# A change to a kernel

A Trainium2 kernel in Tile. Each change is traced through the code before it is run; then its result is given, and at the end why.

## The inputs

From the reference program:

~~~python
D_MODEL = 1024
BATCH = 1
SEQ = 1024
DEPTH = 1
DEC_BATCH = 8
DEC_SEQ = 1
PAST_LEN = 2048
PAGE_SIZE = 128
HEAD_DIM = 64
HEADS_PER_GROUP = 4
DIL_GROUPS = ((128, 1), (512, 4), (2048, 16))
N_HEADS_A = HEADS_PER_GROUP * len(DIL_GROUPS)
D_ATTN = N_HEADS_A * HEAD_DIM
D_GMLP = 512
GMLP_GROUPS = 4
GMLP_GROUP_DIM = D_GMLP // GMLP_GROUPS
CHUNK = 128
D_FF = 2816
N_ADA = 9
EPS = 1e-6
IN_SPLITS = (D_ATTN, 2 * D_ATTN, 3 * D_ATTN, 3 * D_ATTN + D_GMLP, 3 * D_ATTN + 2 * D_GMLP,
             3 * D_ATTN + 2 * D_GMLP + D_MODEL)
D_IN = 3 * D_ATTN + 2 * D_GMLP + 2 * D_MODEL
kernel_name = "hybrid_dilated_attn_gmlp_macaron_decode"
_first_inputs = setup_inputs
_narrow_inputs = setup_inputs
~~~

The reference program's inputs, by name, type and shape:

~~~text
x_prompt: float32 [1, 1024, 1024]
x_sample: float32 [8, 1, 1024]
c_prompt: float32 [1, 1024]
c_sample: float32 [8, 1024]
cache_kv_g0: float32 [1, 8, 128, 2, 4, 64]
cache_kv_g1: float32 [1, 8, 512, 2, 4, 64]
cache_kv_g2: float32 [1, 8, 2048, 2, 4, 64]
ada_w: float32 [1, 1024, 9216]
ada_b: float32 [1, 9216]
norm_g: float32 [1, 3, 1024]
ffn1_up: float32 [1, 1024, 5632]
ffn1_down: float32 [1, 2816, 1024]
w_in: float32 [1, 1024, 5376]
w_branch_a: float32 [1, 768, 1024]
w_branch_b: float32 [1, 512, 1024]
w_out: float32 [1, 1024, 1024]
v_ln_g: float32 [1, 512]
v_ln_b: float32 [1, 512]
w_spatial: float32 [1, 4, 128, 128]
b_spatial: float32 [1, 4, 128]
ffn2_up: float32 [1, 1024, 5632]
ffn2_down: float32 [1, 2816, 1024]
final_g: float32 [1024]
~~~

## The kernel

This version passes the check below. Parts that the changes do not touch are left out, as marked.

~~~python
from collections import deque
from contextlib import ExitStack
import numpy as np
import concourse.bass as bass
from concourse import mybir
from concourse._compat import with_exitstack
FT = mybir.dt.float32
FR = mybir.dt.float32r
AF = mybir.ActivationFunctionType
ALU = mybir.AluOpType
AX = mybir.AxisListType
D = 1024
# ... lines 13 to 15 left out
NT = NP + NS
# ... lines 17 to 19 left out
QW = 258
PW = 516
# ... lines 22 to 24 left out
COL = dict(q=0, k=768, v=1536, u=2304, vb=2816, ga=3328, gb=4352)
# ... lines 26 to 34 left out
    same = (i[None, :] // 64) == (i[:, None] // 64)
# ... lines 36 to 43 left out
class Wt:
    def __init__(self, hi, lo, wc):
        self.hi, self.lo, self.wc = hi, lo, wc
    def at(self, k, j):
        o = k * self.wc + j * 128
        return self.hi[:, o:o + 128], self.lo[:, o:o + 128]
@with_exitstack
def trunk(ctx: ExitStack, tc, a, o):
    nc = tc.nc
    P = 128
    PSUM = bass.MemoryType.PSUM
    mm_f = nc.tensor.matmul
    cpool = ctx.enter_context(tc.tile_pool(name="c", bufs=1))
    qp = ctx.enter_context(tc.tile_pool(name="q", bufs=16))
    rawp = ctx.enter_context(tc.tile_pool(name="raw", bufs=2))
    hip = ctx.enter_context(tc.tile_pool(name="hi", bufs=4))
    lop = ctx.enter_context(tc.tile_pool(name="lo", bufs=4))
    tp = ctx.enter_context(tc.tile_pool(name="t", bufs=7))
    sp = ctx.enter_context(tc.tile_pool(name="s", bufs=4))
    dp = ctx.enter_context(tc.tile_pool(name="d", bufs=1, space=bass.MemoryType.DRAM))
# ... lines 64 to 69 left out
    def qb(dt=FT, name="qb"):
        return qp.tile([P, 2064], dt, tag="q", name=nm(name))
    def four(t):
        return t.rearrange("p (k t) -> p k t", k=4)
    def rows2(t):
        return t.rearrange("p (k t) -> p k t", k=2)
    def tt(dt=FT):
        return tp.tile([P, PW], dt, tag="t", name=nm("t"))
    def two(t):
        return t[:, :PW].rearrange("p (q t) -> p q t", q=2)
    def ends(t, n=4):
        return t.rearrange("p k (q t) -> p k q t", q=2)[:, :, :, 256:]
    def small(n=8):
        return sp.tile([P, 8], FT, tag="s8", name=nm("s"), bufs=6)[:, :n]
    PSB = psp.tile([P, 8, 512], FT, name="PSB")
# ... lines 85 to 91 left out
        q.rotate(-1)
        return PSB[:, i:i + 2, :] if use == "two" else PSB[:, i, :]
    def ps_pt():
        return bank("pt")
    def ps_pv():
        return bank("pv")
    def ps_ms():
        return bank("ms")
# ... lines 100 to 106 stand in the diff
    dealing(**START)
    hi_q, lo_q, smp_q, ada_q = deque(), deque(), deque(), deque()
    pace = [2, 4]
    clock = [0]
    def step(q):
        while q:
            try:
                next(q[0])
# ... lines 115 to 118 left out
    def tick():
        beat[0] += 1
        for g in list(hi_q):
            try:
                next(g)
            except StopIteration:
                hi_q.remove(g)
        if beat[0] % pace[0] == 0:
            step(lo_q)
        if beat[0] % pace[1] == 1:
            step(smp_q)
        step(ada_q)
# ... lines 131 to 134 left out
    for g in range(3):
        n = (LS[g] - 1) * 512
        for b in range(NS):
# ... lines 138 to 143 left out
            for i in range(parts):
                w = rows // parts
                copies.append((t[i * w:(i + 1) * w], s[i * w:(i + 1) * w]))
    def pump_copy():
        if copies:
            t, s = copies.popleft()
            nc.sync.dma_start(t, s)
    slabs, ops = [], []
    def add_slab(src, nk, cols, nw):
        ids = []
        for j in range(nw):
            ids.append(len(ops))
# ... lines 156 to 162 stand in the diff
    marks = deque()
    def open_stretch():
        st["upto"], st["last"] = marks.popleft()
        fill_loads()
    def fill_loads():
        while st["load"] < min(st["upto"], st["free"] + 2):
            i = st["load"]
            sl = slabs[i]
            raw = rawp.tile([P, 2048], FT, tag="raw", name=nm("raw"))
            nc.sync.dma_start(raw[:, :sl["nk"] * sl["cols"]].rearrange("p (k c) -> p k c", k=sl["nk"]), sl["src"])
            raws[i] = raw
            born[i] = clock[0]
            st["load"] += 1
    def advance():
        i, s = ops[st["op"]]
        sl = slabs[i]
        raw = raws[i]
# ... lines 180 to 182 left out
        hi = hip.tile([P, 1024], FR, tag="hi", name=nm("hi"))
        lo = lop.tile([P, 1024], FR, tag="lo", name=nm("lo"))
        v = raw[:, :nk * cols].rearrange("p (k c) -> p k c", k=nk)[:, :, s * wc:(s + 1) * wc]
        h3 = hi[:, :n].rearrange("p (k c) -> p k c", k=nk)
        l3 = lo[:, :n].rearrange("p (k c) -> p k c", k=nk)
        nc.scalar.activation(h3, v, AF.Copy)
        nc.vector.tensor_tensor(l3, v, h3.bitcast(FT), op=ALU.subtract)
        wts_[st["op"]] = Wt(hi, lo, wc)
        st["op"] += 1
        sl["left"] -= 1
        if not sl["left"]:
            del raws[i]
            st["free"] += 1
            fill_loads()
    def pump():
# ... lines 198 to 204 stand in the diff
        while st["op"] <= i:
            advance()
        return wts_[i]
    def mm_chunk(w, j, K, act, c):
        ps = bank("mm")[:, :QW]
        wt = get_wt(w)
        for k in range(K):
            wh, wl = wt.at(k, j)
# ... lines 213 to 216 left out
            if k in (2, 5) and k < K - 1:
                tick()
        return ps
    def mm_pair(w, j, K, act, p, qs=(0, 1)):
        ps = bank("two")[:, :, :QW]
        wt = get_wt(w)
        for k in range(K):
            wh, wl = wt.at(k, j)
            ah, al = act(k, p)
            for q in qs:
                h, l = ah[:, q * QW:(q + 1) * QW], al[:, q * QW:(q + 1) * QW]
                mm_f(ps[:, q, :], wh, h, start=(k == 0), stop=False)
                mm_f(ps[:, q, :], wh, l, start=False, stop=False)
                mm_f(ps[:, q, :], wl, h, start=False, stop=(k == K - 1))
# ... lines 231 to 247 stand in the diff
        nc.sync.dma_start(t, ada_w[:, half * 4:half * 4 + 4, grp * 512:(grp + 1) * 512])
        return t
    ada0, xin, XT = {}, {}, {}
    def load_ada0(grp, *halves):
        for half in halves or (0, 1):
            ada0[grp, half] = ada_load(grp, half)
    def load_x(t):
        if t % 2 == 0:
            xin[t // 2] = rows2(qb(name="xin"))
# ... lines 257 to 273 stand in the diff
    nc.vector.memset(nhalf, -0.5)
    MOD = cpool.tile([P, 72, 9], FT, name="MOD")
    ph = cpool.tile([P, 2048], FT, name="ph")
    RT = ph[:, 512:616]
    STT = cpool.tile([P, 3, 8, 2, 4], FT, name="STT")
    SST = cpool.tile([P, 3, 2, 2], FT, name="SST")
    QSG = [cpool.tile([P, 2, 3, 8], FT, name=f"QSG{i}") for i in range(3)]
    XS = cpool.tile([P, 8, 8], FT, name="XS")
    def rest(n):
        for _ in range(n):
            yield
    scf = ph[:, 256:512].rearrange("p (k t) -> p k t", k=8)
# ... lines 286 to 289 left out
    def ada_stream():
        todo = [(g, h) for g in range(4, 18) for h in range(2)]
        got = {n: ada_load(*todo[n]) for n in range(2)}
        yield from rest(10)
        for n, (grp, half) in enumerate(todo):
            r = got.pop(n)
# ... lines 296 to 301 left out
            if half == 1:
                hi_q.append(ada_fin(grp))
            yield from rest(15)
    def ada_fin(grp):
        ps = ada_ps.pop(grp)
        e = tt()
        nc.scalar.activation(e[:, :512], ps, AF.Copy)
# ... lines 309 to 317 left out
        nc.vector.tensor_reduce(mv, qv[:, :, :9], axis=AX.X, op=ALU.add)
        nc.vector.tensor_tensor(mv, mv, RT[:, n0:n0 + 4, None].to_broadcast([P, 4, 9]), op=ALU.add)
        m = grp // 2
        if m % 3 == 1:
            g0 = 72 + (m // 3) * 8 + (grp % 2) * 4
            nc.vector.scalar_tensor_tensor(mv, mv, 1.0, RT[:, g0:g0 + 4, None].to_broadcast([P, 4, 9]),
                                           op0=ALU.add, op1=ALU.mult)
        elif m % 3 == 2:
            f = 0.5 if m == 5 else 0.25
            nc.vector.tensor_scalar(mv, mv, f, None, op0=ALU.mult)
# ... lines 328 to 333 left out
    def silu_c():
# ... lines 335 to 340 left out
        nc.vector.memset(ph[:, 256:512], 0.0)
        qv = q[:, :128].rearrange("p (k t) -> p k t", k=8)[:, :, :9]
        th = tt()
        t3 = th[:, :72].rearrange("p (k t) -> p k t", k=8)
        nc.scalar.activation(t3, qv, AF.Tanh, scale=0.5)
        nc.vector.scalar_tensor_tensor(t3, t3, 1.0, qv, op0=ALU.add, op1=ALU.mult)
        nc.vector.tensor_scalar(scf[:, :, :9], t3, 0.5, None, op0=ALU.mult)
    def row_stat(row, w, ss, n):
        for h in range(2):
            e = tt()
            v = row[:, h * 512:(h + 1) * 512]
            if h:
                nc.vector.scalar_tensor_tensor(e[:w, :512], v, 1.0, v, op0=ALU.mult, op1=ALU.mult,
# ... lines 354 to 356 left out
    def row_rstd(ss, w, i, n):
        r = R0[:w, i:i + n]
        nc.vector.tensor_tensor(r, ss[:w, :n], ss[:w, 4:4 + n], op=ALU.add)
        nc.vector.tensor_scalar(r, r, 1.0 / D, EPS, op0=ALU.mult, op1=ALU.add)
        nc.gpsimd.tensor_tensor(r, r, nhalf[:w, :n], op=ALU.pow)
    BLOCKS = [(0, 128), (128, 128), (QW, 128), (QW + 128, 128), (256, 2), (QW + 256, 2)]
    accp = {}
    def stat_add(row, k, key, place, alone=False):
        if k == 0:
            accp[key] = [place]
            nc.scalar.activation(place, row, AF.Square)
            return
        s = tt()[:, :row.shape[-1]]
        nc.scalar.activation(s, row, AF.Square)
        if alone:
            accp[key].append(s)
# ... lines 373 to 379 stand in the diff
        ms = ps_ms()
        s, r = small(), small()
        for i, (b, w) in enumerate(blks):
            for n, t in enumerate(parts):
                mm_f(ms[:w, i:i + 1], t[:, b:b + w], ones, start=(n == 0), stop=(n == len(parts) - 1))
        full = sum(w == 128 for b, w in blks)
        for i0, i1, w in ((0, full, 128), (full, len(blks), 2)):
            nc.vector.tensor_scalar(s[:w, i0:i1], ms[:w, i0:i1], 1.0 / D, EPS, op0=ALU.mult, op1=ALU.add)
            nc.gpsimd.tensor_tensor(r[:w, i0:i1], s[:w, i0:i1], nhalf[:w, :i1 - i0], op=ALU.pow)
        yield from rest(then)
        return [r[:w, i:i + 1] for i, (b, w) in enumerate(blks)]
    waiting = set()
    def require(p):
        while any(w[1] == p for w in waiting):
            for g in list(hi_q):
# ... lines 395 to 449 stand in the diff
        for v, (b, w) in zip(rs, BLOCKS):
            mm_f(PSB[:, b0 + b // QW, b % QW:b % QW + w], v.to_broadcast([w, 128]), ident[:w, :w], start=True, stop=True)
        pb = PSB[:, b0:b0 + 2, :QW]
        sh, gp = 24 * i, 24 * i + 8
        ts = tt()[:, :32].rearrange("p (k q t) -> p k q t", k=8, q=2)
        for h in range(2):
            u = ts[:, 4 * h:4 * h + 4]
            mod = lambda n: MOD[:, n + 4 * h:n + 4 * h + 4, 1 + 4 * p:5 + 4 * p].rearrange("p k (q t) -> p k q t", q=2)
            nc.vector.tensor_tensor(u, ends(x[h]), pb[:, None, :, 256:].to_broadcast([P, 4, 2, 2]), op=ALU.mult)
            nc.vector.tensor_tensor(u, u, mod(gp), op=ALU.mult)
            nc.vector.tensor_tensor(u, u, mod(sh), op=ALU.add)
            for k in range(4 * h, 4 * h + 4):
                v = x[h][:, k % 4]
                nc.vector.scalar_tensor_tensor(two(v), two(v), MOD[:, gp + k, 0:1], pb, op0=ALU.mult, op1=ALU.mult)
# ... lines 464 to 466 left out
        yield from (blend if blocks else split_rows)(p, slow)
    def push_norm(i, p, b0, blocks):
        waiting.add((i, p))
        def go():
            yield from pair_norm(i, p, b0, blocks, 1 if p == 0 else 0)
            waiting.discard((i, p))
        hi_q.append(go())
    def keep_x(p, dst):
        for h in range(2):
            nc.sync.dma_start(dst[:, 4 * h:4 * h + 4, p * PW:(p + 1) * PW], XT[p][h])
    class Up:
        ACC = (0, 1, 0, 2, 0, 2, 1)
        AHEAD = 6
        def __init__(self, w, dst):
# ... lines 481 to 483 left out
            self.n, self.next = 7 * NF, 0
            self.raw, self.wt, self.tmp = {}, {}, {}
        def load(self, n):
            if n < NF:
                r = rawp.tile([P, 2048], FT, tag="raw", name=nm("raw"))
                for h in range(2):
                    nc.sync.dma_start(r[:, h * 1024:(h + 1) * 1024].rearrange("p (k c) -> p k c", k=8),
                                      self.w[:, :, h * DFF + n * 128:h * DFF + (n + 1) * 128])
                self.raw[n] = r
        def take(self, s):
            if s >= self.n:
                return
# ... lines 496 to 502 stand in the diff
                f(a1, b1, a1, op=ALU.subtract)
            elif j == 3:
                f(a2, a2, a1, op=ALU.subtract)
                f(a1, b2, a1, op=ALU.subtract)
            self.wt[s] = w, src
        def split(self, s):
            if 0 <= s < self.n:
                w, src = self.wt[s]
                nc.scalar.activation(w[:, :512], src, AF.Copy)
                nc.vector.tensor_tensor(w[:, 512:], src, w[:, :512].bitcast(FT), op=ALU.subtract)
        def prepare(self, s):
            while self.next <= s:
                self.split(self.next - 1)
                self.take(self.next)
                self.next += 1
        def product(self, i, j, halves_):
            w, _ = self.wt[7 * i + j]
            if 1 in halves_:
                del self.wt[7 * i + j]
            go = dict(skip_group_check=True)
            for p in halves_:
                out = PSB[:, 2 * self.ACC[j] + p, :QW]
                for kk in range(4):
                    wh, wl = w[:, kk * 128:(kk + 1) * 128], w[:, 512 + kk * 128:512 + (kk + 1) * 128]
                    h = OPS[p][j]
                    ah, al = h[:, kk * QW:(kk + 1) * QW], h[:, 1032 + kk * QW:1032 + (kk + 1) * QW]
# ... lines 529 to 531 left out
                    if kk % 2:
                        tick()
        def finish(self, i, j, pairs):
            both = len(pairs) == 2
            acc = lambda x: PSB[:, 2 * x:2 * x + 2, :QW] if both else PSB[:, 2 * x + pairs[0], :QW]
            new = lambda: two(tt()) if both else tt()[:, :QW]
# ... lines 538 to 541 left out
            def gate(v):
                u = new()
                nc.scalar.activation(u, v, AF.Tanh, scale=0.5)
                nc.vector.scalar_tensor_tensor(u, u, 1.0, v, op0=ALU.add, op1=ALU.mult)
                return u
            if j == 0:
                t["a"] = new()
                nc.scalar.activation(t["a"], acc(0), AF.Copy)
            elif j == 1:
                nc.vector.tensor_tensor(t["a"], t["a"], acc(1), op=ALU.add)
                t["u"] = gate(t.pop("a"))
            elif j == 2:
                t["b"] = new()
                nc.scalar.activation(t["b"], acc(0), AF.Copy)
            elif j == 3:
                t["c"] = new()
                nc.scalar.activation(t["c"], acc(2), AF.Copy)
            elif j == 4:
                t["d"] = new()
                nc.scalar.activation(t["d"], acc(0), AF.Copy)
                nc.vector.tensor_tensor(t["c"], t["c"], acc(0), op=ALU.add)
# ... lines 563 to 575 stand in the diff
                for j in range(7):
                    self.prepare(min(7 * i + j + self.AHEAD, self.n if n else 7))
                    if j == 2 and n != 1:
                        self.load(i + 2)
                    if n < 2 and j == 0:
                        require(pairs[0])
                    self.product(i, j, pairs)
                    self.finish(i, j, pairs)
                    hook(n, j)
    class Down:
        FIRST = [sum(PARTS[:i]) for i in range(len(PARTS))]
        def __init__(self, wd, src, res, gate, samples):
# ... lines 588 to 590 left out
            for i0, n in zip(self.FIRST, PARTS):
                if n == 4:
                    s = add_slab(wd[:, i0:i0 + 4, :512], 4, 512, 2) + add_slab(wd[:, i0:i0 + 4, 512:], 4, 512, 2)
                    self.plan.append([(s[m // 2], m % 2) for m in range(8)])
                else:
                    s = add_slab(wd[:, i0:i0 + n, :], n, 1024, 2)
                    self.plan.append([(s[m // 4], m % 4) for m in range(8)])
        def rows(self, tiles, i):
            if PARTS[i] == 4:
                return [four(t) for t in tiles]
# ... lines 601 to 604 left out
        def load(self, i):
            if i < len(PARTS):
                self.raw[i] = self.rows([qb(name="g") for _ in range(self.count(i))], i)
                for p in range(2):
                    nc.gpsimd.dma_start(self.raw[i][p], self.src[:, self.FIRST[i]:self.FIRST[i] + PARTS[i],
                                                                 p * PW:(p + 1) * PW])
        def split(self, i, wait):
            yield from rest(wait)
            self.hl[i] = [self.rows([qb(FR, "g") for _ in range(self.count(i))], i) for _ in range(2)]
            raw = self.raw.pop(i)
            for p in range(2):
                for k in range(0, PARTS[i], 2):
                    hi, lo = (self.hl[i][z][p][:, k:k + 2] for z in range(2))
                    v = raw[p][:, k:k + 2]
                    nc.scalar.activation(hi, v, AF.Copy)
                    yield
                    nc.vector.tensor_tensor(lo, v, hi.bitcast(FT), op=ALU.subtract)
                    yield
        def hook(self, n, j, turns):
            if n == turns - 2 and j == 2:
                self.load(0)
            if n < turns - 1:
                return
            if j == 0:
                for _ in self.split(0, 0):
                    pass
            elif j == 1:
                open_stretch()
                self.load(1)
            elif j == 2:
                for p in range(2):
                    XT[p] = [four(qb(name="x")) for h in range(2)]
                for h in range(2):
                    for p in range(2):
                        src, x = self.res[:, 4 * h:4 * h + 4, p * PW:(p + 1) * PW], XT[p][h]
# ... lines 640 to 642 left out
                        for q in range(2):
                            nc.gpsimd.dma_start(x[:, :, q * QW:q * QW + 256], src[:, :, q * QW:q * QW + 256])
# ... lines 645 to 648 left out
            elif j == 5:
                self.load(2)
                advance()
        def job(self, i, m, p, qs, then):
            w, j = self.plan[i][m]
            act = lambda k, p: tuple(self.hl[i][z][p][:, k] for z in range(2))
            def f():
                ps = mm_pair(w, j, PARTS[i], act, p, qs)[:, qs[0]:qs[-1] + 1]
                x = two(XT[p][m // 4][:, m % 4])[:, qs[0]:qs[-1] + 1]
                g = self.gate + m
                nc.vector.scalar_tensor_tensor(x[:, :, :256], ps[:, :, :256], MOD[:, g, 0:1], x[:, :, :256],
                                               op0=ALU.mult, op1=ALU.add)
# ... lines 661 to 664 left out
                nc.vector.tensor_tensor(s, ps[:, :, 256:], mod, op=ALU.mult)
                nc.vector.tensor_tensor(x[:, :, 256:], s, x[:, :, 256:], op=ALU.add)
                then(m, p, qs)
            return [w], f
        def run(self, then, final):
            dealing(**LOWER)
            ahead = None
            for i in range(len(PARTS)):
                if ahead in hi_q:
                    hi_q.remove(ahead)
                    for _ in ahead:
# ... lines 676 to 679 left out
                ahead = self.split(i + 1, 6 if i == 0 else 0)
                hi_q.append(ahead)
                if i:
                    self.load(i + 2)
                run([self.job(i, m, p, (0, 1), lambda *_: None) for n in range(0, 8, 2) for p in range(2) for m in (n, n + 1)])
    g_d = dp.tile([P, NF, NT], FT, name="g_d")
    xs_d = dp.tile([P, 8, NT], FT, name="xs_d")
    x2_d = dp.tile([P, 8, NT], FT, name="x2_d")
    up1, down1 = Up(a["ffn1_up"], g_d), Down(a["ffn1_down"], g_d, xs_d, 16, XS)
    win = a["w_in"][0].rearrange("(k p) c -> p k c", p=128)
    def in_slab(col, n=1):
        return add_slab(win[:, :, col:col + 128 * n], 8, 128 * n, n)
    p_qkv = []
    for s in range(6):
        p_qkv.append([in_slab(COL[x] + s * 128)[0] for x in ("v", "k", "q")])
    p_ga = sum((in_slab(COL["ga"] + i * 128, 2) for i in range(0, 8, 2)), [])
    p_gb = sum((in_slab(COL["gb"] + i * 128, 2) for i in range(0, 4, 2)), [])
    p_vb = in_slab(COL["vb"], 2) + in_slab(COL["vb"] + 256, 2)
    p_u = in_slab(COL["u"], 2) + in_slab(COL["u"] + 256, 2)
    p_gb += sum((in_slab(COL["gb"] + i * 128, 2) for i in range(4, 8, 2)), [])
    wbb = a["w_branch_b"][0].rearrange("(k p) c -> p k c", p=128)
    p_bb = []
    for m in range(0, 8, 4):
        w = add_slab(wbb[:, :, m * 128:m * 128 + 512], 4, 512, 2)
        p_bb += [(w[0], 0), (w[0], 1), (w[1], 0), (w[1], 1)]
# ... lines 705 to 711 stand in the diff
    load_ada0(0, 1)
# ... lines 713 to 723 stand in the diff
    def raw_x(t):
        row = xin[t // 2][:, t % 2, :1024]
        c0 = PW * (t // 4) + BLOCKS[t % 4][0]
        for h in range(2):
            q = bank("tr")
            for k in range(4):
                nc.tensor.transpose(q[:, k * 128:(k + 1) * 128], row[:, (h * 4 + k) * 128:(h * 4 + k + 1) * 128], ident)
            e = tt()[:, :512]
            if h:
# ... lines 733 to 747 stand in the diff
            nc.tensor.transpose(q[:, k * 8:(k + 1) * 8], srow[:, k * 128:(k + 1) * 128], ident[:8, :8])
        nc.vector.tensor_copy(XS, q[:, :64].rearrange("p (k t) -> p k t", k=8))
        ss = small()
        row_stat(srow, 8, ss, 0)
        row_rstd(ss, 8, 8, 1)
        e = tt()
        nc.vector.tensor_scalar(e[:8, 64:72], ident[:8, :8], R0[:8, 8:9], None, op0=ALU.mult)
        q = ps_pt()
        for k in range(8):
            mm_f(q[:, k * 8:(k + 1) * 8], srow[:, k * 128:(k + 1) * 128], e[:8, 64:72], start=True, stop=True)
        SXT[0] = v = e[:, :64].rearrange("p (k t) -> p k t", k=8)
        nc.vector.tensor_copy(v, q[:, :64].rearrange("p (k t) -> p k t", k=8))
    def sample_norm(h):
        v = SXT[0][:, 4 * h:4 * h + 4]
        nc.vector.tensor_tensor(v, v, MOD[:, 8 + 4 * h:12 + 4 * h, 1:9], op=ALU.mult)
        for p in range(2):
            c = 4 * p
            nc.vector.tensor_tensor(ends(XT[p][h]), v[:, :, c:c + 4].rearrange("p k (q t) -> p k q t", q=2),
                                    MOD[:, 4 * h:4 * h + 4, 1 + c:5 + c].rearrange("p k (q t) -> p k q t", q=2), op=ALU.add)
    def scaled(p, k):
        q = bank("nx")
        for n in range(4):
            mm_f(q[:, n * 128:(n + 1) * 128], xin[2 * p + n // 2][:, n % 2, k * 128:(k + 1) * 128],
                 DG[p][:, n * 128:(n + 1) * 128], start=True, stop=True)
        return q
    def modulate(p, k, q):
        nc.scalar.activation(two(XT[p][k // 4][:, k % 4])[:, :, :256], q.rearrange("p (q t) -> p q t", q=2), AF.Identity,
                             bias=MOD[:, k, 0:1], scale=MOD[:, 8 + k, 0:1])
    def steps(g, n=99):
        for _ in range(n):
            if next(g, 0) == 0:
                return
    silu_c()
    mods = {g: first_mods(g) for g in range(4)}
    fins = {g: ada_fin(g) for g in range(4)}
    steps(mods[0])
# ... lines 784 to 792 stand in the diff
    steps(fins[2])
# ... lines 794 to 806 stand in the diff
    for k in range(4, 8):
# ... lines 808 to 822 stand in the diff
    hi_q.append(second_half())
    waiting.add((0, 1))
    def hook1(n, j):
        if n == len(up1.turns) - 2 and j == 0:
            drain(ada_q)
            while hi_q:
                tick()
            nc.vector.tensor_copy(R0[:, :8], RT[:, 96:104])
# ... lines 831 to 834 left out
    def last1(m, p, qs):
        stat_pair(XT[p][m // 4][:, m % 4], m, p)
        if m == 7:
            keep_x(p, xs_d)
# ... lines 839 to 841 left out
    sg_d = dp.tile([P, 8, NT], FT, name="sg_d")
    sb_d = dp.tile([P, 8, NT], FT, name="sb_d")
    tb_d = dp.tile([P, 8, NT], FT, name="tb_d")
    def plain(k, c):
        t = PLAIN[c // 2][2 * (k // 4) + c % 2]
        o_ = k % 4 * QW
        return t[:, o_:o_ + QW], t[:, 1032 + o_:1032 + o_ + QW]
    def in_jobs(ws, evac, outer=False):
        def job(i, c):
            def f():
                require(c // 2)
                evac(i, c, mm_chunk(ws[i], 0, 8, plain, c))
            return [ws[i]], f
        n = range(len(ws))
# ... lines 856 to 858 left out
    def gate_out(m0, dst):
        held = {}
        def evac(i, c, ps):
            p, q = divmod(c, 2)
            if q == 0:
                held[i] = tt()
            nc.scalar.activation(held[i][:, q * QW:(q + 1) * QW], ps, AF.Tanh, scale=0.5)
            if q == 1:
                nc.gpsimd.dma_start(dst[:, m0 + i, p * PW:(p + 1) * PW], held.pop(i))
        return evac
    QK, AT = {}, []
    QB = ph[:, :512].rearrange("p (j b c) -> p j b c", j=2, b=8)
    def perm(v, g, c0, c1):
        d = DIL[g]
        if d == 1:
            return v[:, c0:c1]
        return v.rearrange("p (r a) -> p a r", r=d)[:, c0 // d:c1 // d, :]
    def qkv_evac(g, j, u):
        s = 2 * g + j
        def evac(i, c, ps):
# ... lines 879 to 883 left out
            row = QK["v"][:, j, :1024] if u == 2 else QK[s][:, u, :1024]
            dst = perm(row, g, c * 256, c * 256 + 256)
# ... lines 886 to 890 left out
            else:
                nc.scalar.activation(dst, src, AF.Copy)
            nc.scalar.activation(QSG[g][:, j, u, 2 * c:2 * c + 2], ps[:, 256:], AF.Copy)
# ... lines 894 to 908 left out
    def attend(g, j):
        s = 2 * g + j
        if not AT:
            AT.extend(rows2(qb(name="at")) for _ in range(3))
        VT = QK["t"][:, j, :1024].rearrange("p (b c) -> p b c", b=8)
        q_, k_, v_ = QK[s][:, 0], QK[s][:, 1], QK["v"][:, j]
        for hf in range(2):
# ... lines 916 to 919 left out
            nc.scalar.activation(VT[:, hf * 4:hf * 4 + 4, :], q.rearrange("p (b c) -> p b c", b=4), AF.Copy)
# ... lines 921 to 924 left out
        for bl in kb:
# ... lines 926 to 930 left out
            nc.scalar.activation(e[:, :n], q[:, :n], AF.Copy)
# ... lines 932 to 942 left out
        def score(n):
# ... lines 944 to 946 left out
            for h in range(2):
                S = ps_sc()
                hs = slice(64 * h, 64 * h + 64)
                for u in range(2):
                    i, lo = i0 + u, los[u]
                    mm_f(S[:, u * 256 + lo:(u + 1) * 256], q_[hs, i * 128:(i + 1) * 128],
                         k_[hs, i * 128 - 128 + lo:(i + 1) * 128], start=True, stop=True)
                e = tt()
                es.append(e)
                e3 = e[:, :512].rearrange("p (u k) -> p u k", u=2)
                S3 = S.rearrange("p (u k) -> p u k", u=2)
                if los[0] == los[1]:
                    lo = los[0]
                    mk = cst[:, C_M2:C_M2 + 128] if g == 2 else cst[:, C_MP + lo:C_MP + 256]
                    nc.vector.tensor_tensor(e3[:, :, lo:], S3[:, :, lo:], mk[:, None, :].to_broadcast([P, 2, 256 - lo]),
                                            op=ALU.add)
                    nc.vector.tensor_reduce(STT[:, g, i0:i0 + 2, 0, 2 * j + h], e3[:, :, lo:], axis=AX.X, op=ALU.max)
# ... lines 964 to 1219 left out
    def gmlp():
# ... lines 1221 to 1223 left out
        for t in range(8):
# ... lines 1225 to 1235 left out
            if t == 3:
# ... lines 1237 to 1240 left out
                nc.vector.scalar_tensor_tensor(wsT, tri, 0.0, q.rearrange("p (g i) -> p g i", g=4),
                                               op0=ALU.is_equal, op1=ALU.mult)
# ... lines 1243 to 1246 left out
            yield from rest(3)
# ... lines 1248 to 1258 left out
        for t in range(8):
# ... lines 1260 to 1268 left out
            nc.vector.tensor_tensor(e[:, :512], mx, bs, op=ALU.add)
            nc.vector.tensor_tensor(u, e3, u, op=ALU.mult)
            if t == 3:
# ... lines 1272 to 1275 left out
                nc.vector.tensor_tensor(s3, q3, w00[:, :, None].to_broadcast([P, 4, 8]), op=ALU.mult)
                b0 = bs.rearrange("p (g i) -> p g i", g=4)[:, :, 0:1].to_broadcast([P, 4, 8])
                nc.vector.tensor_tensor(s3, s3, b0, op=ALU.add)
            yield from rest(2)
        for p in range(2):
            sv = s3[:, :, 4 * p:4 * p + 4].rearrange("p f (q t) -> p f q t", q=2)
            nc.vector.tensor_tensor(ends(U[p]), sv, ends(U[p]), op=ALU.mult)
    def copy_to(dst, flag):
        def evac(i, c, ps):
            nc.scalar.activation(dst[c // 2][:, i, c % 2 * QW:(c % 2 + 1) * QW], ps, AF.Copy)
# ... lines 1286 to 1288 left out
    lo_q.append(gmlp())
    run(in_jobs(p_vb, copy_to(V, v_done), True))
    run(in_jobs(p_u, copy_to(U, u_done), True))
    GM, AS = {}, {}
    def split_g(p):
        GM[p] = [four(qb(FR, "gm")) for _ in range(2)]
        hi, lo = GM[p]
        for k in range(0, 4, 2):
            src = U[p][:, k:k + 2]
            nc.scalar.activation(hi[:, k:k + 2], src, AF.Copy)
            nc.vector.tensor_tensor(lo[:, k:k + 2], src, hi[:, k:k + 2].bitcast(FT), op=ALU.subtract)
            yield
    def split_a():
        for s in range(6):
            g, j = divmod(s, 2)
            for p in range(2):
                if j == 0:
                    AS[p, g] = qb(FR, "as").rearrange("p (z j t) -> p z j t", z=2, j=2)
                hi, lo = (two(AS[p, g][:, z, j]) for z in range(2))
                for o_, n, d0, d1 in ((p * 512, 512, 0, 256), (NP + 4 * p, 4, 256, QW)):
                    src = AT[g][:, j, o_:o_ + n].rearrange("p (q t) -> p q t", q=2)
                    nc.scalar.activation(hi[:, :, d0:d1], src, AF.Copy)
                    nc.vector.tensor_tensor(lo[:, :, d0:d1], src, hi[:, :, d0:d1].bitcast(FT), op=ALU.subtract)
                yield
                yield
    def now(g, *args):
        return [([], lambda: hi_q.append(g(*args)))]
    ld = {}
    def fetch(key, d, m, p):
        ld[key] = [tt() for _ in d]
        for t, s in zip(ld[key], d):
            nc.gpsimd.dma_start(t, s[:, m, p * PW:(p + 1) * PW])
# ... lines 1321 to 1327 left out
    def bb_job(n):
# ... lines 1329 to 1331 left out
        def f():
# ... lines 1333 to 1336 left out
            t, = ld.pop(("b", n))
            nc.vector.scalar_tensor_tensor(two(t), two(t), 1.0, pb, op0=ALU.add, op1=ALU.mult)
            nc.sync.dma_start(tb_d[:, m, p * PW:(p + 1) * PW], t)
        return [wb], f
    jobs = in_jobs(p_gb[4:], gate_out(4, sb_d), True)
    run(jobs[:8] + [([], lambda: drain(lo_q))] + now(split_g, 0) + now(split_g, 1) + jobs[8:]
        + [([], lambda: [fetch_bb(0), fetch_bb(1)])])
    while hi_q:
        tick()
    dealing(**PAIRS)
    hi_q.append(split_a())
    run([bb_job(n) for n in range(16)])
    pace[:] = 2, 4
    while hi_q:
        tick()
    act_a = lambda k, p: tuple(AS[p, k // 2][:, z, k % 2] for z in range(2))
    M = {}
    def merged(k, p):
        return tuple(four(t)[:, k % 4] for t in M[p, k // 4])
    def ba_job(n):
        m, p = divmod(n, 2)
        def f():
            fetch_ba(n + 1)
            ps = mm_pair(p_ba[m], 0, 6, act_a, p)
            x1, x2 = ld.pop(("a", n))
            nc.vector.scalar_tensor_tensor(two(x1), two(x1), 1.0, ps, op0=ALU.add, op1=ALU.mult)
            nc.vector.tensor_tensor(x1, x1, x2, op=ALU.add)
            if m % 4 == 0:
                M[p, m // 4] = qb(FR, "m"), qb(FR, "m")
            hi, lo = merged(m, p)
            nc.scalar.activation(hi, x1, AF.Copy)
            nc.vector.tensor_tensor(lo, x1, hi.bitcast(FT), op=ALU.subtract)
# ... lines 1369 to 1386 stand in the diff
                                           op0=ALU.mult, op1=ALU.add)
            s = small(4).rearrange("p (q t) -> p q t", q=2)
# ... lines 1389 to 1396 stand in the diff
                up2.load(0)
# ... lines 1398 to 1406 stand in the diff
    run([out_job(n) for n in range(16)])
    dealing(**UPPER)
    fgc = R0[:, :8]
    fgb = ph[:, :1024]
    def hook2(n, j):
        if n == 5 and j == 0:
            nc.gpsimd.dma_start(fgb, bcast(a["final_g"], 1024))
        down2.hook(n, j, len(up2.turns))
        if n >= 4 and j == 2:
            pump_copy()
    up2.run(hook2)
    SPOT = {(0, 0): (1024, 1540), (1, 0): (1540, 1798), (1, 1): (1024, 1282)}
    def last2(m, p, qs):
        key = p, qs[0]
        last = key == (1, 1)
        c0, c1 = qs[0] * QW, (qs[-1] + 1) * QW
        x = XT[p][m // 4][:, m % 4, c0:c1]
        stat_add(x, m, key, ph[:, slice(*SPOT[key])], last and m == 7)
        if last and m < 4:
            v = x[:, :256]
            nc.scalar.activation(v, v, AF.Copy, scale=fgc[:, m:m + 1])
        if m == 7:
            hi_q.append(finish_last() if last else finish(p, qs))
    def turned(p, b, w, hf, q):
        for k in range(4):
            nc.tensor.transpose(q[:w, k * 128:(k + 1) * 128], XT[p][hf][:, k, b:b + w], ident)
        return q
    def scaled(row, w, hf, q, r):
        f4 = lambda v: v.rearrange("p (f c) -> p f c", f=4)
        nc.vector.scalar_tensor_tensor(f4(row[:w, hf * 512:(hf + 1) * 512]), f4(q[:w, :]), r,
                                       f4(fgb[:w, hf * 512:(hf + 1) * 512]), op0=ALU.mult, op1=ALU.mult)
    def out_rows(p, b, w):
        q, t = divmod(b, QW)
# ... lines 1440 to 1443 left out
    def shifted(blks, q0):
        return [(b - q0 * QW, w) for b, w in blks]
    def finish(p, qs):
        blks = [v for v in BLOCKS if v[0] // QW in qs]
        rs = yield from rstd((p, qs[0]), shifted(blks, qs[0]), 5, 3)
        for (b, w), r in zip(blks, rs):
            row = rows2(qb(name="y"))[:, 0, :1024]
            for hf in range(2):
                scaled(row, w, hf, turned(p, b, w, hf, ps_pt() if hf else ps_pv()), r)
                yield
            nc.sync.dma_start(out_rows(p, b, w), row[:w])
    def finish_last():
        blks = [v for v in BLOCKS if v[0] // QW == 1]
# ... lines 1457 to 1459 left out
        rs = yield from rstd((1, 1), shifted(blks, 1), 0, 0)
# ... lines 1461 to 1465 left out
        rows_ = [rows2(qb(name="y"))[:, 0, :1024] for _ in blks]
        for n, (b, w) in enumerate(blks[:2]):
            nc.scalar.activation(rows_[n][:, :512], banks[n, 0], AF.Copy, scale=rs[n])
            scaled(rows_[n], w, 1, banks[n, 1], rs[n])
            nc.sync.dma_start(out_rows(1, b, w), rows_[n])
        for hf in range(2):
            scaled(rows_[2], w2, hf, banks[2, hf], rs[2])
# ... lines 1473 to 1478 left out
_INS = ['x_prompt', 'x_sample', 'c_prompt', 'c_sample', 'cache_kv_g0', 'cache_kv_g1', 'cache_kv_g2', 'ada_w', 'ada_b',
# ... lines 1480 to 1483 left out
def build(shapes):
# ... lines 1485 to 1487 left out
    a = {n: nc.dram_tensor(f"in_{n}_dram", s, FT, kind="ExternalInput").ap() for n, s in shapes.items()}
    o = [nc.dram_tensor(f"out_{i}_dram", s, FT, kind="ExternalOutput").ap() for i, s in enumerate(_OUTS)]
# ... lines 1490 to 1492 left out
def kernel(**inputs):
    from concourse.bass_utils import run_bass_kernel_spmd as _run
# ... lines 1495 to 1499 left out
~~~

## The check

Each version is built for the chip and then run in the instruction-level simulator with its race detector on. The run must end, and the outputs must be finite and agree with the reference within bounds. A version can fail by a data race, a semaphore race, a deadlock, NaN or inf, wrong values, a read of memory that it has not written, or a refusal by the build. The simulator fills memory that was never written with NaN and refuses most reads of bytes that still belong to an earlier tile. Tile gives a tile its slot at its first write; tiles of one tag take their slots in the order in which the code first writes them, while other ready work may be reordered; a deadlock over slots is found when the kernel is built.

## Change 1, to the kernel above

~~~diff
--- before.py
+++ after.py
@@ -100,7 +100,7 @@
     def ps_sc():
         return bank("sc")
     START = dict(sc=(2, 4), pt=(7,), ms=(7,), tr=(0, 7), nx=(1, 3, 5, 6))
-    UPPER = dict(sc=(6,), pt=(7,), ms=(3,), nx=(1, 3, 5, 6))
+    UPPER = dict(sc=(6,), pt=(7,), ms=(3,), nx=(1, 3, 5, 6), tr=(6, 7))
     LOWER = dict(two=(2, 4, 0), pt=(7,), pv=(6,), ms=(7,))
     MIDDLE = dict(mm=(0, 1, 2), sc=(3, 4), pt=(5,), pv=(6,), ms=(7,))
     PAIRS = dict(two=(0, 2), ms=(7,))
@@ -156,7 +156,7 @@
             ops.append((len(slabs), j))
         slabs.append(dict(src=src, nk=nk, cols=cols, nw=nw, left=nw))
         return ids
-    st = dict(load=0, free=0, op=0, dead=0, upto=0, last=0)
+    st = dict(load=0, free=0, op=0, done=0, upto=0, last=0)
     raws, born, wts_ = {}, {}, {}
     def stretch():
         marks.append((len(slabs), len(ops)))
@@ -198,7 +198,7 @@
         if st["op"] >= st["last"]:
             return
         i, s = ops[st["op"]]
-        if i not in raws or clock[0] - born[i] < 2 or st["op"] - st["dead"] >= 4:
+        if i not in raws or clock[0] - born[i] < 2 or st["op"] - st["done"] >= 4:
             return
         advance()
     def get_wt(i):
@@ -231,17 +231,14 @@
             if k < K - 1 and (len(qs) == 2 or k % 2):
                 tick()
         return ps
-    def after(rest):
-        if rest:
-            st["dead"] = max(st["dead"], min(rest))
-        clock[0] += 1
-        pump()
-        tick()
     def run(jobs):
         for n, (ws, f) in enumerate(jobs):
             f()
             if ws:
-                after([w for m in jobs[n + 1:] for w in m[0]] or [max(ws) + 1])
+                st["done"] += sum(all(w not in m[0] for m in jobs[n + 1:]) for w in ws)
+                clock[0] += 1
+                pump()
+                tick()
     ada_w = a["ada_w"][0].rearrange("(k p) c -> p k c", p=128)
     def ada_load(grp, half):
         t = qb(name="ada")[:, :2048].rearrange("p (k c) -> p k c", k=4)
@@ -257,17 +254,17 @@
         nc.sync.dma_start(xin[t // 2][:, t % 2, :1024], a["x_prompt"][0, t * 128:(t + 1) * 128, :])
     cs_rows = rows2(qb(name="cs"))
     crow, srow = cs_rows[:9, 0, :1024], cs_rows[:8, 1, :1024]
-    load_ada0(0, 0)
     nc.scalar.dma_start(crow[0:1], a["c_prompt"])
     nc.sync.dma_start(crow[1:9], a["c_sample"])
     cst = cpool.tile([P, C_END], FT, name="cst")
     nc.sync.dma_start(cst[:, :C_M0], a["consts"][:, :C_M0])
     ident = cst[:, C_ID:C_ID + 128]
-    nc.scalar.dma_start(srow, a["x_sample"].rearrange("b t d -> (b t) d"))
     rows = tt()
     nc.scalar.dma_start(rows[0:72, :128], a["ada_b"].rearrange("l (n p) -> (l n) p", p=128))
     nc.scalar.dma_start(rows[72:96, :128], a["norm_g"].rearrange("l i (n p) -> (l i n) p", p=128))
     nc.scalar.dma_start(rows[96:104, :128], a["final_g"].rearrange("(n p) -> n p", p=128))
+    load_ada0(0, 0)
+    nc.scalar.dma_start(srow, a["x_sample"].rearrange("b t d -> (b t) d"))
     mis = cpool.tile([P, 24], FT, name="mis")
     R0, ones, nhalf, w00 = mis[:, 0:9], mis[:, 9:10], mis[:, 10:14], mis[:, 14:18]
     nc.vector.memset(ones, 1.0)
@@ -373,7 +370,7 @@
         else:
             nc.gpsimd.tensor_tensor(accp[key][0], accp[key][0], s, op=ALU.add)
     def stat_pair(row, k, p):
-        stat_add(row, k, p, ph[:, 1024:1540] if p == 0 else ph[:, :PW])
+        stat_add(row, k, p, ph[:, 1024:1540] if p == 0 else ph[:, :PW], k == 7)
     def rstd(key, blks, wait, then):
         parts = accp.pop(key)
         yield from rest(wait)
@@ -395,55 +392,67 @@
                 if next(g, 0) == 0:
                     hi_q.remove(g)
     OPS, PLAIN = {}, {}
-    def halves(t):
+    def high(t):
         w = qb(FR, "h")
-        hi, lo = (four(w[:, z:z + 1032]) for z in (0, 1032))
-        nc.scalar.activation(hi, t, AF.Copy)
-        nc.vector.tensor_tensor(lo, t, hi.bitcast(FT), op=ALU.subtract)
+        nc.scalar.activation(four(w[:, :1032]), t, AF.Copy)
         return w
+    def low(w, t):
+        nc.vector.tensor_tensor(four(w[:, 1032:]), t, four(w[:, :1032]).bitcast(FT), op=ALU.subtract)
     def split_rows(p, slow):
-        x = XT[p]
         PLAIN[p] = []
+        last = None
         for h in range(2):
             for q in range(2):
-                PLAIN[p].append(halves(x[h][:, :, q * QW:(q + 1) * QW]))
+                t = XT[p][h][:, :, q * QW:(q + 1) * QW]
+                w = high(t)
+                PLAIN[p].append(w)
+                if last:
+                    low(*last)
+                last = w, t
                 yield from rest(1 + slow)
+        low(*last)
     def blend(p, slow):
         x = XT[p]
         B = [[x[h][:, :, q * QW:(q + 1) * QW] for q in range(2)] for h in range(2)]
         H = OPS[p] = [None] * 7
-        pool, dve = nc.gpsimd.tensor_tensor, nc.vector.tensor_tensor
+        dve = nc.vector.tensor_tensor
         t3 = [tt().rearrange("p (k t) -> p k t", k=2) for _ in range(2)]
+        gap = 2 if slow else 1
+        H[0] = high(B[0][0])
+        H[1] = high(B[1][0])
+        low(H[0], B[0][0])
+        yield from rest(gap)
+        low(H[1], B[1][0])
+        yield from rest(gap)
         for z in range(2):
-            (pool if slow else dve)(t3[z], B[1][1][:, 2 * z:2 * z + 2], B[0][1][:, 2 * z:2 * z + 2], op=ALU.subtract)
-        pool(B[0][1], B[0][1], B[0][0], op=ALU.subtract)
-        H[0] = halves(B[0][0])
-        yield from rest(1 + slow)
-        H[1] = halves(B[1][0])
-        yield from rest(1 + slow)
-        if slow:
-            H[6] = halves(B[1][1])
-            yield from rest(2 * slow)
+            dve(t3[z], B[1][1][:, 2 * z:2 * z + 2], B[0][1][:, 2 * z:2 * z + 2], op=ALU.subtract)
+        H[6] = high(B[1][1])
+        yield from rest(gap)
+        dve(B[0][1], B[0][1], B[0][0], op=ALU.subtract)
+        yield from rest(gap)
         for z in range(2):
             v = B[0][0][:, 2 * z:2 * z + 2]
-            (pool if slow else dve)(v, v, t3[z], op=ALU.add)
-        if slow:
-            yield from rest(3 * slow)
-        H[2] = halves(B[0][0])
-        yield from rest(1 + slow)
+            dve(v, v, t3[z], op=ALU.add)
+        H[2] = high(B[0][0])
+        yield from rest(gap)
         w = H[3] = qb(FR, "h")
+        part = lambda o_, z: w[:, o_ + z * PW:o_ + z * PW + PW].rearrange("p (k t) -> p k t", k=2)
         for z in range(2):
-            hi, lo = (w[:, o_ + z * PW:o_ + z * PW + PW].rearrange("p (k t) -> p k t", k=2) for o_ in (0, 1032))
-            nc.scalar.activation(hi, t3[z], AF.Copy)
-            dve(lo, t3[z], hi.bitcast(FT), op=ALU.subtract)
-        yield from rest(1 + slow)
-        H[4] = halves(B[0][1])
-        yield from rest(1 + slow)
+            nc.scalar.activation(part(0, z), t3[z], AF.Copy)
+        low(H[2], B[0][0])
+        yield from rest(gap)
+        for z in range(2):
+            dve(part(1032, z), t3[z], part(0, z).bitcast(FT), op=ALU.subtract)
+        H[4] = high(B[0][1])
+        yield from rest(gap)
         dve(B[1][0], B[1][0], B[0][0], op=ALU.subtract)
-        H[5] = halves(B[1][0])
-        yield from rest(1 + slow)
-        if not slow:
-            H[6] = halves(B[1][1])
+        H[5] = high(B[1][0])
+        yield from rest(gap)
+        low(H[4], B[0][1])
+        yield from rest(gap)
+        low(H[5], B[1][0])
+        yield from rest(gap)
+        low(H[6], B[1][1])
     def pair_norm(i, p, b0, blocks, slow):
         x = XT[p]
         rs = yield from rstd(p, BLOCKS, 5, 3)
@@ -496,7 +505,7 @@
             n, j = divmod(s, 7)
             a1, a2, b1, b2 = (self.raw[n][:, q * 512:(q + 1) * 512] for q in range(4))
             w = hip.tile([P, 1024], FR, tag="hi", name=nm("hi")) if s % 2 else lop.tile([P, 1024], FR, tag="lo", name=nm("lo"))
-            f = nc.gpsimd.tensor_tensor
+            f = nc.vector.tensor_tensor
             src = (a1, a2, a1, a1, b1, b2, a2)[j]
             if j == 2:
                 f(b1, b1, b2, op=ALU.add)
@@ -563,13 +572,13 @@
             elif j == 5:
                 nc.vector.tensor_tensor(t["b"], t["b"], acc(2), op=ALU.add)
                 u = t.pop("u")
-                nc.gpsimd.tensor_tensor(u, u, t.pop("b"), op=ALU.mult)
+                nc.vector.tensor_tensor(u, u, t.pop("b"), op=ALU.mult)
                 store(u, 0)
             else:
                 v = t.pop("d")
                 nc.vector.tensor_tensor(v, v, acc(1), op=ALU.add)
                 u = gate(v)
-                nc.gpsimd.tensor_tensor(u, u, t.pop("c"), op=ALU.mult)
+                nc.vector.tensor_tensor(u, u, t.pop("c"), op=ALU.mult)
                 store(u, 1)
         def run(self, hook):
             for n, (i, pairs) in enumerate(self.turns):
@@ -705,7 +714,10 @@
     wba = a["w_branch_a"][0].rearrange("(k p) c -> p k c", p=128)
     p_ba = sum((add_slab(wba[:, :, i * 128:i * 128 + 256], 6, 256, 2) for i in range(0, 8, 2)), [])
     wo = a["w_out"][0].rearrange("(k p) c -> p k c", p=128)
-    p_wo = [sum((add_slab(wo[:, :, h * 256:h * 256 + 256], 8, 256, 2) for h in range(4)), []) for _ in range(2)]
+    wo_slab = lambda h: add_slab(wo[:, :, h * 256:h * 256 + 256], 8, 256, 2)
+    p_wo = [sum((wo_slab(h) for h in range(4)), [])]
+    p_wo.append([wo_slab(1), wo_slab(0)])
+    p_wo[1] = p_wo[1][1] + p_wo[1][0] + p_wo[0][4:]
     stretch()
     up2, down2 = Up(a["ffn2_up"], g_d), Down(a["ffn2_down"], g_d, x2_d, 64, None)
     stretch()
@@ -713,11 +725,11 @@
     for t in range(4):
         load_x(t)
     load_ada0(2)
-    for t in range(4, 8):
-        load_x(t)
     up1.load(0)
     for grp in (1, 3):
         load_ada0(grp)
+    for t in range(4, 8):
+        load_x(t)
     up1.load(1)
     nc.sync.dma_start(cst[:, C_M0:], a["consts"][:, C_M0:])
     SXT, DG = {}, {}
@@ -733,15 +745,18 @@
                 nc.vector.tensor_copy(e, q)
             else:
                 nc.scalar.activation(e, q, AF.Copy)
-            nc.sync.dma_start(xs_d[:, 4 * h:4 * h + 4, c0:c0 + 128], e.rearrange("p (k t) -> p k t", k=4))
+            nc.gpsimd.dma_start(xs_d[:, 4 * h:4 * h + 4, c0:c0 + 128], e.rearrange("p (k t) -> p k t", k=4))
     def row_scales(p):
         ss = small()
         for n in range(4):
             row_stat(xin[2 * p + n // 2][:, n % 2, :1024], 128, ss, n)
+            if n % 2:
+                yield
         row_rstd(ss, 128, 4 * p, 4)
         DG[p] = tt()
         for n in range(4):
             nc.vector.tensor_scalar(DG[p][:, n * 128:(n + 1) * 128], ident, R0[:, 4 * p + n:4 * p + n + 1], None, op0=ALU.mult)
+        yield
     def sample_rows():
         q = ps_pt()
         for k in range(8):
@@ -784,9 +799,7 @@
     steps(fins[0], 1)
     sample_rows()
     steps(fins[0])
-    row_scales(0)
-    for t in range(4):
-        raw_x(t)
+    steps(row_scales(0))
     XT[0], XT[1] = ([four(qb(name="x")) for h in range(2)] for p in range(2))
     got = [scaled(0, k) for k in range(4)]
     steps(mods[2])
@@ -794,13 +807,10 @@
     for k in range(4):
         modulate(0, k, got[k])
     sample_norm(0)
-    row_scales(1)
-    for t in range(4, 8):
-        raw_x(t)
-    for k in range(4):
-        modulate(1, k, scaled(1, k))
     got = [scaled(0, k) for k in range(4, 8)]
     up1.prepare(1)
+    for t in range(4):
+        raw_x(t)
     for grp in (1, 3):
         steps(mods[grp])
         steps(fins[grp])
@@ -808,15 +818,19 @@
         modulate(0, k, got[k - 4])
     sample_norm(1)
     def second_half():
-        for k in range(4, 8):
+        yield from row_scales(1)
+        for k in range(8):
             modulate(1, k, scaled(1, k))
             yield
         yield from blend(1, 0)
         waiting.discard((0, 1))
+        for t in range(4, 8):
+            yield
+            raw_x(t)
         ada_q.append(ada_stream())
     b = blend(0, 0)
     for s in range(2, up1.AHEAD):
-        steps(b, 1)
+        steps(b, 2)
         up1.prepare(s)
     steps(b)
     dealing(**UPPER)
@@ -1369,18 +1383,18 @@
         return [p_ba[m]], f
     run([ba_job(n) for n in range(16)])
     xl = {}
+    pm = [(0, m) for m in range(8)] + [(1, m) for m in range(7, -1, -1)]
     def xold(n):
         if n < 16:
-            p, m = divmod(n, 8)
+            p, m = pm[n]
             xl[n] = tt()
             nc.gpsimd.dma_start(xl[n], xs_d[:, m, p * PW:(p + 1) * PW])
-    ahead = [0]
     def out_job(n):
-        p, m = divmod(n, 8)
+        p, m = pm[n]
         def f():
             xold(n + 2)
             ps = mm_pair(p_wo[p][m], 0, 8, merged, p)
-            if m == 0:
+            if n % 8 == 0:
                 XT[p] = [four(qb(name="x")) for h in range(2)]
             x, old = XT[p][m // 4][:, m % 4], two(xl.pop(n))
             nc.vector.scalar_tensor_tensor(two(x)[:, :, :256], ps[:, :, :256], MOD[:, 40 + m, 0:1], old[:, :, :256],
@@ -1389,8 +1403,8 @@
             mod = MOD[:, 40 + m, 1 + 4 * p:5 + 4 * p].rearrange("p (q t) -> p q t", q=2)
             nc.vector.tensor_tensor(s, ps[:, :, 256:], mod, op=ALU.mult)
             nc.vector.tensor_tensor(two(x)[:, :, 256:], s, old[:, :, 256:], op=ALU.add)
-            stat_pair(x, m, p)
-            if m == 7:
+            stat_pair(x, n % 8, p)
+            if n % 8 == 7:
                 keep_x(p, x2_d)
                 push_norm(2, p, 4 if p == 0 else 6, True)
             if n == 11:
@@ -1398,9 +1412,7 @@
             elif n == 13:
                 up2.load(1)
             if n >= 13:
-                for _ in range(2):
-                    up2.prepare(ahead[0])
-                    ahead[0] += 1
+                up2.prepare(2 * n - 25)
         return [p_wo[p][m]], f
     xold(0)
     xold(1)
~~~

### Trace

1. Hunks in order.
- UPPER gains `tr=(6, 7)`: PSUM banks 6 and 7.
- `dead` becomes `done`, and `after` is removed; `run` now counts finished weights. This gates tags hi and lo.
- Start loads are reordered within the sync and scalar queues.
- `stat_pair` passes `alone` at k == 7, so one tag-t tile is kept.
- `halves` is divided into `high` and `low`; `split_rows` and `blend` are re-ordered (tag q, XT written in place).
- `take` and `finish` move from gpsimd to vector.
- The second half of `p_wo` reloads only two slabs and reuses four weights.
- Start order changes: `row_scales` becomes a generator, raw_x stores go through gpsimd, and raw_x(4..7) moves after `blend(1, 0)`.
- `out_job` follows `pm`, and `prepare(2 * n - 25)` replaces a counter.

2. Banks. Up products use `2 * self.ACC[j] + p` with ACC at most 2, so banks 0 to 5. `tr` in 6, 7 does not meet them. `nx` (1, 3, 5, 6) is used only by `scaled(1,k)`, while turn 0 uses even banks for pair 0. Is `scaled(1,k)` over before pair 1 uses banks 1, 3, 5? `require(pairs[0])` runs before `self.product` and empties the generator up to `waiting.discard((0, 1))`, after all eight modulates. In START, `got` holds 1, 3, 5, 6 while raw_x(0..3) uses 0 and 7: disjoint. Sharing of 6 and 7 is by accesses to PSB, which Tile orders.

3. Weight reuse. Let the first wo op be a. `p_wo[0]` = a..a+7. The next calls add slab 1 as a+8, a+9 and slab 0 as a+10, a+11. `p_wo[1][1] + p_wo[1][0] + p_wo[0][4:]` gives a+10, a+11, a+8, a+9, a+4..a+7, so m indexes the right columns. `pm` second half: m = 7, 6, 5, 4 use a+7..a+4; m = 3, 2 use a+9, a+8; m = 1, 0 use a+11, a+10.
Is a live weight overwritten? After n=3, done is a+4; n=4..7 add nothing, as their weights recur. After n=8 weight a+7 is finished, done is a+5, and with op = a+8 the difference is 3, so `advance()` writes a+8. Live then are a+4, a+5, a+6: one hi slot and one lo slot are free. n=9, 10, 11 likewise allow a+9, a+10, a+11. Counting freed slots, not the minimum index, fits four buffers. `wts_` still holds a+4..a+7 under their indices.

4. Raw slots and `up2`. Slabs are b..b+5. `fill_loads` loads b+5 once b+3 is consumed, which is when a+7 is advanced. `up2.load(0)` at n=11 can take b+4's slot once a+9 is split; `load(1)` takes b+5's once a+11 is. `prepare` at n = 13, 14, 15 gets 1, 3, 5, the same two takes each as before. lo tiles: split 0 at n=13 needs a slot while a+8, a+10, a+11 live: four. At n=14 split 2 joins 0, a+10, a+11: four. At n=15 0, 2, 4 and a+10: four. Every slot comes from a matmul earlier in the code.

5. `run` elsewhere. Printed jobs carry single weights, and every weight's uses lie in one `run` list: Down's `plan` per part, `p_bb` in one list, `p_ba` in one. No weight is counted twice there. The qkv job list is left out; it is not judged.

6. `blend` values. H0 and its low read B00 before `dve(v, v, t3[z], op=ALU.add)`. H1 and its low read B10 before its subtraction. t3 reads B01 before `dve(B[0][1], ...)`, which reads the old B00. H2's low reads the new B00, not altered afterwards; H5 reads B10 minus the new B00, as before. H6's B11 is never written. `low` slices `w[:, 1032:]`, 1032 columns as 4 x 258: shapes match, and the high part is written first.

7. Slots of tag q (16) in `second_half`. raw_x(4..7) now comes after the blend, so xin[2] and xin[3] stay held. Live during `blend(1, 0)`: 2 xin, 2 XT[1], 7 OPS[0] = 11. H0, H1, H6, H2, H3 bring 16. H4 is the 17th and H5 the 18th. OPS[0] is read through all turns, and XT[1] is needed to the blend's end. So H4 must wait for an xin tile, whose last reads come later in the code. Does this lock?

8. Follow it. The generator's resumptions are 3 for scales, 8 for modulates, then the blend as 12 to 22. Turn 0 gives 7 products x 2 ticks = 14, so 15 to 22 run inside `require(1)`, with H4 at 18 and H5 at 19. Then product j=0 of turn 1 ticks twice: raw_x(4), raw_x(5). Product j=1 ticks twice: raw_x(6), raw_x(7).
Those transposes read xin and `ident`, and write banks 6 and 7; none reads H4 or H5. Their `e = tt()` are tag t: between H4 and raw_x(4) no other t tile is first written, since t3 was written at 14 and last read before H4. Between raw_x(5) and raw_x(6) stands `t["a"]`, which needs only OPS[1][0]. Product j=1 needs OPS[1][1], also done. Product j=4 is the first to need H4, and it follows all four raw_x. The later q tiles, the ada loads, come after H5.

9. So raw_x(4), (5) free xin[2] for H4, and raw_x(6), (7) free xin[3] for H5, provided this ready work passes the ACT write of H4 and the DVE lows behind it. As the check's text is read here: Only first writes of one tag keep code order, so it may. There is no cycle, only a stall. This is the tightest place. ada_stream's two loads then stand beside 14 OPS tiles: 16, with XT[1] released after `low(H[6], B[1][1])`.

10. Tag t (7). In turn 0 `finish` holds at most four at once (u, b, c, d, or u, c, d and a gate tile), with `DG[1]` at most 5. DG[1] ends at resumption 11; t3 is written at 14. In `out_job`, three xl, two t3, one square and the kept square make at most 7, and the kept square is read in `rstd` before that pair's t3 is written. No lock.

11. `alone` at k == 7: `rstd` sums `parts` with start on n == 0 and stop on the last, one column finished before the next starts, so the bits that a start clears over the bank, as the PSUM page states, harm no open sum. The tile is 516 wide and BLOCKS ends at 516.

12. Remaining. Vector now does the SBUF fp32 subtracts and multiplies: legal. raw_x's stores to xs_d go through gpsimd; Down's reads of xs_d come later, and Tile waits for completion, which the DMA page requires rather than queue order. `steps(row_scales(0))` works, as yields give None. `sample_norm` writes the ends of XT[1]; `modulate(1,k)` writes the other columns, all before the blend. In `out_job`, XT[1] is made at n == 8 and all m are written before `keep_x`.

13. Weighing. No fault was followed to failure. Riskiest is H4's slot, held by xin[2] until a later raw_x; it is closed by the `raw_x(t)` loop, which uses nothing of H4 and precedes product j=4. The residue is a slot deadlock at build should the reordering fall short. The forecast is a pass.

Verdict before the run: it passes the check (chance of passing: 77 in 100).

### Result

The version deadlocked.

~~~text
DeadlockException: Deadlock detected!
Tile h89_637 (needed by I-638, InstActivation from kernel.py::397) is waiting for a slot of tag 'q' of pool 'q' (bufs=16); all of that tag's slots are held by h52_389, h53_391, h55_402, h57_412, h58_414, h60_423, h61_426, h83_595, h84_597, h85_618, h87_629, h88_631, x35_229, x36_230, xin14_133, xin15_136.
If the tiles on a line above must be live at the same time, raise bufs= for their tag or give some of them another tag.
  line 1509, in kernel: nc = build({n: v.shape for n, v in arrays.items()})
  line 1502, in build: with _tile.TileContext(nc) as tc:
~~~

## Trying a fix

Steps 7 to 9 found the wait but judged it harmless. `h89_637` is H4. The sixteen holders are seven `OPS[0]` tiles, H0, H1, H6, H2, H3 (`h83_595` to `h88_631`), `x35_229`, `x36_230` for `XT[1]`, and `xin14_133`, `xin15_136`, whose last reads stand after the blend.

~~~diff
--- before.py
+++ after.py
@@ -823,9 +823,9 @@
             modulate(1, k, scaled(1, k))
             yield
+        for t in range(4, 8):
+            raw_x(t)
+            yield
         yield from blend(1, 0)
         waiting.discard((0, 1))
-        for t in range(4, 8):
-            yield
-            raw_x(t)
         ada_q.append(ada_stream())
     b = blend(0, 0)
~~~

With the four `raw_x` calls ahead of the blend, both xin tiles end before H0. The peak is then seven `OPS[0]`, two `XT[1]` and seven new tiles: exactly 16. Banks 6 and 7 are used before `ada_stream` starts. In tag t, two short `e` tiles join at most five of turn 0, with `DG[1]` already finished. The main risk is a later fault in the reordered output weights, or one resting on left-out lines. Chance of passing: 77 in 100.

The patched version passed the check.

The run confirms that placing `raw_x(4)` to `raw_x(7)` ahead of `blend(1, 0)` cures the fault for the check; the patched version was not run on a chip. It does not show why the build failed to carry those calls past H4. Given up is their place after the blend: by the trace's count of 14 ticks, the whole blend now falls inside `require(1)`. Nothing else needed mending.

## Why change 1 failed

Before the change, `raw_x(t)` for t from 4 to 7 stood ahead of `second_half`, and the remaining `xin` reads, those of `scaled(1, k)`, came before `blend(1, 0)`. The blend's seven new tiles therefore found their slots.

On a chip. The build stops while the instructions are being ordered, so no program exists and nothing reaches a chip.

On a chip. The build stops while the instructions are being ordered, so no program exists and nothing reaches a chip.

The trace in hindsight. Step 7 counted the holders rightly. Step 9 went wrong: "Only first writes of one tag keep code order, so it may. There is no cycle, only a stall." The stated rule says that other ready work may be reordered, but under this kernel's `tc.manual_schedule()` it may not pass a blocked write on the same engine; the step took it that it may and hung the verdict on it.

Step 8 asked whether the transposes read H4 or H5, whether their `e` tiles find slots of tag t, and which product first needs H4. It named banks 6 and 7 but left out the line `nc.scalar.activation(e, q, AF.Copy)`, on the same engine as the blocked write, and the reuse of the two banks of `tr=(6, 7)`, which four transposed halves per `xin` tile must share. Freeing `xin[2]` therefore needs at least one scalar copy that the code places after H4. That this copy is what held the build up is likely, not shown: the message names no such pair.

Step 13 named the right place but called it closed by the `raw_x(t)` loop, which does not follow, for the same reason, and forecast a pass.

To carry over. When a change moves the last readers of a pool tile later in the code, count the tag's live tiles at each first write. If a write can get its slot only from readers placed after it, treat that as a deadlock risk, and check which engines and PSUM banks those readers share with the blocked write.
